# A change to a kernel

A Trainium2 kernel in Tile for eight cores. Each change is traced through the code before it is run; then its result is given, and at the end why.

## The reference

~~~python
import math
import jax
import jax.numpy as jnp
from jax import lax
import numpy as np
D_MODEL = 2048
BATCH = 1
SEQ = 256
DEPTH = 2
N_MIXERS = 2
N_ATTN_LAYERS = (DEPTH + 1) // 2
N_CONV_LAYERS = DEPTH // 2
HEAD_DIM = 128
N_HEADS = D_MODEL // HEAD_DIM
N_KV_HEADS = 4
N_REP = N_HEADS // N_KV_HEADS
IDX_HEADS = 16
IDX_DIM = 64
TOPK_MAX = 256
Q_BLOCK = 128
CONV_WIDTH = 3
FFN_HIDDEN = int(math.ceil(8 * D_MODEL / 3 / 256) * 256)
ROPE_THETA = 10000.0
RMS_EPS = 1e-6
Q_COLS = N_HEADS * HEAD_DIM
KV_COLS = N_KV_HEADS * HEAD_DIM
QI_COLS = IDX_HEADS * IDX_DIM
ATTN_IN_COLS = Q_COLS + 2 * KV_COLS + QI_COLS + IDX_DIM + IDX_HEADS
ATTN_SPLITS = (Q_COLS, Q_COLS + KV_COLS, Q_COLS + 2 * KV_COLS,
               Q_COLS + 2 * KV_COLS + QI_COLS, Q_COLS + 2 * KV_COLS + QI_COLS + IDX_DIM)
kernel_name = "hybrid_dsa_shortconv_swiglu"
def _rmsnorm(x, g):
    xf = x.astype(jnp.float32)
    y = xf * lax.rsqrt(jnp.mean(xf * xf, axis=-1, keepdims=True) + RMS_EPS)
    return (y * g.astype(jnp.float32)).astype(x.dtype)
def _rope_tables(seq_len, dim):
    inv_freq = 1.0 / (ROPE_THETA ** (jnp.arange(0, dim, 2, dtype=jnp.float32) / dim))
    ang = jnp.arange(seq_len, dtype=jnp.float32)[:, None] * inv_freq[None, :]
    return jnp.cos(ang)[None, :, None, :], jnp.sin(ang)[None, :, None, :]
def _rope(x, cos, sin):
    xf = x.astype(jnp.float32)
    x1, x2 = jnp.split(xf, 2, axis=-1)
    out = jnp.concatenate([x1 * cos - x2 * sin, x2 * cos + x1 * sin], axis=-1)
    return out.astype(x.dtype)
def _dsa_mixer(h, w_in, q_norm, k_norm, w_out):
    B, S, _ = h.shape
    proj = h @ w_in
    q, k, v, qi, ki, wi = jnp.split(proj, ATTN_SPLITS, axis=-1)
    q = q.reshape(B, S, N_HEADS, HEAD_DIM)
    k = k.reshape(B, S, N_KV_HEADS, HEAD_DIM)
    v = v.reshape(B, S, N_KV_HEADS, HEAD_DIM)
    qi = qi.reshape(B, S, IDX_HEADS, IDX_DIM)
    ki = ki.reshape(B, S, 1, IDX_DIM)
    cos_h, sin_h = _rope_tables(S, HEAD_DIM)
    cos_i, sin_i = _rope_tables(S, IDX_DIM)
    q = _rope(_rmsnorm(q, q_norm), cos_h, sin_h)
    k = _rope(_rmsnorm(k, k_norm), cos_h, sin_h)
    qi = _rope(qi, cos_i, sin_i)
    ki = _rope(ki, cos_i, sin_i)[:, :, 0, :]
    wi = wi * (IDX_HEADS ** -0.5 * IDX_DIM ** -0.5)
    topk = min(TOPK_MAX, S // 4)
    key_pos = jnp.arange(S)
    batch_idx = jnp.arange(B)[:, None, None]
    scale = HEAD_DIM ** -0.5
    def block(qb):
        start = qb * Q_BLOCK
        tq = start + jnp.arange(Q_BLOCK)
        qi_b = lax.dynamic_slice_in_dim(qi, start, Q_BLOCK, axis=1)
        wi_b = lax.dynamic_slice_in_dim(wi, start, Q_BLOCK, axis=1)
        q_b = lax.dynamic_slice_in_dim(q, start, Q_BLOCK, axis=1)
        rel = jax.nn.relu(jnp.einsum('bqhd,bsd->bqhs', qi_b, ki).astype(jnp.float32))
        idx_score = jnp.einsum('bqhs,bqh->bqs', rel, wi_b.astype(jnp.float32))
        causal = key_pos[None, None, :] <= tq[None, :, None]
        idx_score = jnp.where(causal, idx_score, -jnp.inf)
        _, sel = lax.top_k(idx_score, topk)
        k_sel = k[batch_idx, sel]
        v_sel = v[batch_idx, sel]
        q_g = q_b.reshape(B, Q_BLOCK, N_KV_HEADS, N_REP, HEAD_DIM)
        logits = jnp.einsum('bqgrd,bqkgd->bqgrk', q_g, k_sel).astype(jnp.float32) * scale
        valid = (sel <= tq[None, :, None])[:, :, None, None, :]
        p = jax.nn.softmax(jnp.where(valid, logits, -jnp.inf), axis=-1).astype(v.dtype)
        o = jnp.einsum('bqgrk,bqkgd->bqgrd', p, v_sel)
        return o.reshape(B, Q_BLOCK, N_HEADS * HEAD_DIM)
    o = lax.map(block, jnp.arange(S // Q_BLOCK))
    o = jnp.transpose(o, (1, 0, 2, 3)).reshape(B, S, N_HEADS * HEAD_DIM)
    return o @ w_out
def _shortconv_mixer(h, w_in, conv_w, w_out):
    proj = h @ w_in
    b_gate, c_gate, u = jnp.split(proj, 3, axis=-1)
    z = c_gate * u
    zp = jnp.pad(z, ((0, 0), (CONV_WIDTH - 1, 0), (0, 0)))
    y = conv_w[0] * zp[:, :-2] + conv_w[1] * zp[:, 1:-1] + conv_w[2] * zp[:, 2:]
    return (b_gate * y) @ w_out
def _swiglu(h, w_gate, w_up, w_down):
    return (jax.nn.silu(h @ w_gate) * (h @ w_up)) @ w_down
def setup_float32(seed: int = 0) -> dict:
    key = jax.random.key(0)
    ks = jax.random.split(key, 16)
    f32 = jnp.float32
    def w(k, shape, fan_in):
        return jax.random.normal(k, shape, f32) * (fan_in ** -0.5)
    def gain(k, shape):
        return 1.0 + 0.02 * jax.random.normal(k, shape, f32)
    na, nc = N_ATTN_LAYERS, N_CONV_LAYERS
    return {
        "x": jax.random.normal(ks[0], (BATCH, SEQ, D_MODEL), f32),
        "attn_norm": gain(ks[1], (na, D_MODEL)),
        "attn_w_in": w(ks[2], (na, D_MODEL, ATTN_IN_COLS), D_MODEL),
        "attn_q_norm": gain(ks[3], (na, HEAD_DIM)),
        "attn_k_norm": gain(ks[4], (na, HEAD_DIM)),
        "attn_w_out": w(ks[5], (na, N_HEADS * HEAD_DIM, D_MODEL), N_HEADS * HEAD_DIM),
        "conv_norm": gain(ks[6], (nc, D_MODEL)),
        "conv_w_in": w(ks[7], (nc, D_MODEL, 3 * D_MODEL), D_MODEL),
        "conv_w": w(ks[8], (nc, CONV_WIDTH, D_MODEL), CONV_WIDTH),
        "conv_w_out": w(ks[9], (nc, D_MODEL, D_MODEL), D_MODEL),
        "ffn_norm": gain(ks[10], (DEPTH, D_MODEL)),
        "ffn_w_gate": w(ks[11], (DEPTH, D_MODEL, FFN_HIDDEN), D_MODEL),
        "ffn_w_up": w(ks[12], (DEPTH, D_MODEL, FFN_HIDDEN), D_MODEL),
        "ffn_w_down": w(ks[13], (DEPTH, FFN_HIDDEN, D_MODEL), FFN_HIDDEN),
    }
def reference_float32(x, attn_norm, attn_w_in, attn_q_norm, attn_k_norm, attn_w_out,
              conv_norm, conv_w_in, conv_w, conv_w_out,
              ffn_norm, ffn_w_gate, ffn_w_up, ffn_w_down):
    for i in range(DEPTH):
        j = i // N_MIXERS
        if i % N_MIXERS == 0:
            x = x + _dsa_mixer(_rmsnorm(x, attn_norm[j]), attn_w_in[j], attn_q_norm[j],
                               attn_k_norm[j], attn_w_out[j])
        else:
            x = x + _shortconv_mixer(_rmsnorm(x, conv_norm[j]), conv_w_in[j], conv_w[j], conv_w_out[j])
        x = x + _swiglu(_rmsnorm(x, ffn_norm[i]), ffn_w_gate[i], ffn_w_up[i], ffn_w_down[i])
    return x
_drawn_inputs = setup_float32
def setup_float32(seed=0):
    import zlib
    import numpy as np
    out = dict(_drawn_inputs(seed))
    spreads = {}
    factors = {'attn_q_norm': 8.0, 'attn_k_norm': 8.0, 'conv_norm': 2.828, 'ffn_norm': 3.277}
    for name, (base, spread) in spreads.items():
        noise = np.random.default_rng([zlib.crc32(name.encode()), seed]).standard_normal(out[name].shape)
        drawn = base * np.exp(spread * noise) if base else spread * noise
        out[name] = jnp.asarray(drawn.astype(out[name].dtype))
    for name, factor in factors.items():
        out[name] = (out[name] * factor).astype(out[name].dtype)
    return out
def setup_inputs():
    return {k: jnp.asarray(v).astype(jnp.bfloat16) for k, v in setup_float32(0).items()}
def reference(**inputs):
    out = reference_float32(**{k: v.astype(jnp.float32) for k, v in inputs.items()})
    return jax.tree.map(lambda v: v.astype(jnp.bfloat16), out)
~~~

## The kernel

This version passes the check below.

~~~python
import numpy as np
import concourse.bass as bass
from concourse import mybir
BF = mybir.dt.bfloat16
F32 = mybir.dt.float32
ACT = mybir.ActivationFunctionType
OP = mybir.AluOpType
AX = mybir.AxisListType
G8 = [list(range(8))]
ALL = ("core_a", "core_b", "hbm")
NEG = -1.0e30
EPS = 1e-6
def input_shard_spec():
    return {
        "attn_w_out": (None, None, ALL),
        "conv_w": (None, None, ALL),
        "conv_norm": (None, ALL),
        "conv_w_out": (None, None, ALL),
        "ffn_norm": (None, ALL),
        "ffn_w_gate": (None, None, ALL),
        "ffn_w_up": (None, None, ALL),
        "ffn_w_down": (None, None, ALL),
    }
def _tables():
    def cs(dim):
        inv = 1.0 / (np.float32(10000.0) ** (np.arange(0, dim, 2, dtype=np.float32) / np.float32(dim)))
        ang = np.arange(256, dtype=np.float32)[:, None] * inv[None, :].astype(np.float32)
        return np.cos(ang).astype(np.float32), np.sin(ang).astype(np.float32)
    ch, sh = cs(128)
    ci, si = cs(64)
    tab = np.concatenate([ch, sh, ci, -si, si], axis=1)
    return np.ascontiguousarray(tab.reshape(2, 128, 224).transpose(1, 0, 2)).astype(np.float32)
def kernel(tc, ins, outs):
    nc = tc.nc
    out = outs[0]
    sync = mybir.DependencyInfo(mybir.DependencyClass.Sync, mybir.DependencyReason.DATA)
    pid = nc.sync.partition_id()
    grp = pid // 2
    wdmas = []
    ncoll = [0]
    def coll(outs_, ins_, pattern, kind, inc=16, **kw):
        ncoll[0] += 1
        with tc.collective(replica_groups=G8, shared_outs=[outs_], sems=1, stream=f"c{ncoll[0] % 12}") as cc:
            cc.remote_dma_broadcast_einops(outs_, ins_, remote_sem=cc.sems[0], **{kind: pattern}, **kw)
            cc.wait_inc(cc.sems[0], inc, acquire=[outs_])
    def wload(dst, src, depth=3, slow=False):
        d = nc.sync.dma_start(out=dst, in_=src, allow_slow_non_contiguous=True) if slow else \
            nc.sync.dma_start(out=dst, in_=src)
        if len(wdmas) >= depth:
            tc.add_manual_dep(d.ins, wdmas[-depth].ins.name, sync, reason="throttle")
        wdmas.append(d)
        return d
    with (
        tc.sbuf_pool(name="const", bufs=1) as cp,
        tc.sbuf_pool(name="wts", bufs=1) as wp,
        tc.sbuf_pool(name="act", bufs=1) as ap,
        tc.psum_pool(name="psum", bufs=1) as pp,
        tc.manual_schedule(engines={mybir.EngineType.PE, mybir.EngineType.Activation, mybir.EngineType.DVE}),
    ):
        def ps(tag, bufs, dtype=F32, name=None):
            n = 512 if dtype == F32 else 1024
            return pp.tile([128, n], dtype, tag=tag, bufs=bufs, name=name or tag)
        tab_d = nc.inline_tensor(_tables(), name="ropetab")
        wsel_d = nc.inline_tensor(np.ascontiguousarray(np.broadcast_to(np.eye(16, dtype=np.float32), (128, 16, 16))),
                                  name="headpick")
        idn_d = nc.inline_tensor(np.eye(128, dtype=np.float32), name="identity")
        fill = cp.tile([128, 512], BF, name="fill")
        nc.vector.memset(fill[:], 0.0)
        gains = cp.tile([28, 128], BF, name="gains")
        nc.scalar.dma_start(out=gains[0:16, :], in_=ins["attn_norm"][0].rearrange("(k p) -> k p", p=128))
        ident_b = cp.tile([128, 128], BF, name="ident_b")
        ident_f = cp.tile([128, 128], F32, name="ident_f")
        nc.scalar.dma_start(out=ident_f[:], in_=idn_d[:])
        ones_f = cp.tile([128, 128], F32, name="ones_f")
        nc.vector.memset(ones_f[:], 1.0)
        pfill = pp.tile([128, 512], F32, name="pfill")
        def keep_warm(n, after=None):
            for _ in range(n):
                i = nc.tensor.matmul(pfill[:], lhsT=fill[:, 0:128], rhs=fill[:], start=True, stop=True)
                if after is not None:
                    tc.add_manual_dep(i.ins, after.ins.name, sync, reason="pace")
        keep_warm(8)
        caus_b = cp.tile([128, 128], BF, name="caus_b")
        nc.gpsimd.memset(caus_b[:], 0.0)
        nc.gpsimd.affine_select(out=caus_b[:], in_=caus_b[:], pattern=[[-1, 128]], compare_op=OP.is_ge,
                                fill=NEG, base=0, channel_multiplier=1)
        nc.vector.tensor_copy(ident_b[:], ident_f[:])
        mhalf = cp.tile([128, 3], F32, name="mhalf")
        nc.vector.memset(mhalf[:], -0.5)
        warm = cp.tile([128, 4], F32, name="warm")
        nc.scalar.activation(warm[:, 0:3], mhalf[:], ACT.Exp)
        wsend = cp.tile([128, 2], BF, name="wsend")
        nc.vector.memset(wsend[:], 0.0)
        wrecv = cp.tile([128, 8, 2], BF, name="wrecv")
        coll(wrecv[:], wsend[:], "R p f -> S p R f", "repeat")
        gT = cp.tile([128, 28], F32, name="gT")
        agf = gT[:, 0:16]
        fg = gT[:, 16:20].rearrange("p (l j) -> p l j", l=2)
        cg = gT[:, 20:22]
        cwf = gT[:, 22:28].rearrange("p (w j) -> p w j", w=3)
        m_t = [cp.tile([128, 6, 128], BF, name=f"m{t}") for t in range(2)]
        wo = wp.tile([128, 16, 256], BF, name="wo")
        def gu_tiles(layer, cs=range(8)):
            return ([wp.tile([128, 2, 768], BF, tag="gua", bufs=8, name=f"gua{layer}_{c}") for c in cs],
                    [wp.tile([128, 2, 704], BF, tag="gub", bufs=8, name=f"gub{layer}_{c}") for c in cs])
        def dn_tiles(layer):
            return ([wp.tile([128, 5, 256], BF, tag="dn", bufs=8, name=f"dn{layer}_{r}") for r in range(8)],
                    wp.tile([128, 4, 256], BF, tag="dnx", bufs=1, name=f"dnx{layer}"))
        def load_gu(layer, tiles):
            for half, a, b, u in ((0, 0, 384, 384), (1, 384, 704, 384)):
                for c in range(8):
                    for o, w in ((0, "ffn_w_gate"), (u, "ffn_w_up")):
                        wload(tiles[half][c][:, :, o:o + b - a],
                              ins[w][layer, c * 256:(c + 1) * 256, a:b].rearrange("(k p) f -> p k f", p=128), 4)
        def load_dn(layer, tiles):
            full, rest = tiles
            w = ins["ffn_w_down"][layer]
            for r in range(8):
                d = nc.sync.dma_start(out=rest[16 * r:16 * r + 16],
                                      in_=w[r * 704 + 640:(r + 1) * 704, :].rearrange("(j p) f -> p j f", p=16))
                if r == 0:
                    tc.add_manual_dep(d.ins, wdmas[-4].ins.name, sync, reason="throttle")
            for r in range(8):
                wload(full[r][:], w[r * 704:r * 704 + 640, :].rearrange("(i p) f -> p i f", p=128), 2 + layer)
        xres = ap.tile([128, 2, 256], F32, name="xres")
        def newton_rsqrt(v, n, tagp, pool):
            I32 = mybir.dt.int32
            k = 0.703952253
            y = pool.tile([128, n], F32, tag=tagp + "y", bufs=2, name="nry")
            a = pool.tile([128, n], F32, tag=tagp + "a", bufs=2, name="nra")
            hv = pool.tile([128, n], F32, tag=tagp + "h", bufs=2, name="nrh")
            nc.vector.tensor_scalar(y[:].bitcast(I32), v.bitcast(I32), 1, None, OP.logical_shift_right)
            nc.vector.tensor_scalar(y[:].bitcast(I32), y[:].bitcast(I32), -1.0, float(0x5F1FFFF9), OP.mult, OP.add)
            nc.vector.tensor_scalar(hv[:], v, 0.5 * k * k, None, OP.mult)
            for w, c in ((v, 2.38924456), (hv[:], 1.5)):
                nc.vector.scalar_tensor_tensor(a[:], y[:], y[:, 0:1], w, OP.mult, OP.mult)
                nc.vector.scalar_tensor_tensor(y[:], a[:], c, y[:], OP.subtract, OP.mult)
            return y, k
        def proj_out(w, src, t, mid=None):
            p = ps("mm", 2)
            for j in range(2):
                for kt in range(16):
                    nc.tensor.matmul(p[:, j * 128:(j + 1) * 128], lhsT=w[:, kt, j * 128:(j + 1) * 128],
                                     rhs=src[:, kt // 2, (kt % 2) * 128:(kt % 2) * 128 + 128],
                                     start=(kt == 0), stop=(kt == 15))
                if j == 0 and mid:
                    mid()
            xr = xres[:, :, t * 128:(t + 1) * 128]
            nc.vector.tensor_tensor(xr, p[:, 0:256].rearrange("p (j f) -> p j f", j=2), xr, OP.add)
        def xpre(gain, t):
            xr = xres[:, :, t * 128:(t + 1) * 128]
            msg = ap.tile([128, 258], BF, tag="msg", bufs=2, name="msg")
            sq = ap.tile([128, 2, 128], F32, tag="sq", bufs=1, name="sq")
            nc.scalar.activation(sq[:], xr, ACT.Square)
            for j in range(2):
                nc.vector.tensor_scalar(msg[:, j * 128:(j + 1) * 128], xr[:, j], gain[:, j:j + 1], None, OP.mult)
            return msg, sq
        def xgo(msg, sq):
            p = ps("tp", 2)
            for j in range(2):
                nc.tensor.matmul(p[:, 0:1], lhsT=sq[:, j], rhs=ones_f[:, 0:1], start=(j == 0), stop=(j == 1))
            nc.vector.tensor_copy(msg[:, 256:257], p[:, 0:1])
            nc.vector.tensor_tensor(msg[:, 257:258], p[:, 0:1], msg[:, 256:257], OP.subtract)
            ev = ap.tile([128, 8, 258], BF, tag="xg", bufs=2, name="xg")
            coll(ev[:], msg[:], "R p f -> S p R f", "repeat")
            return ev
        def xstat(ev):
            ss = ap.tile([128, 1], F32, tag="ss", bufs=2, name="ss")
            nc.vector.tensor_reduce(ss[:], ev[:, :, 256:258], AX.XY, OP.add)
            nc.vector.tensor_scalar(ss[:], ss[:], 1.0 / 2048, EPS, OP.mult, OP.add)
            ry, c = newton_rsqrt(ss[:], 1, "nc", ap)
            dg = ap.tile([128, 128], F32, tag="dg", bufs=2, name="dg")
            nc.vector.tensor_scalar(dg[:], ident_f[:], ry[:, 0:1], c, OP.mult, OP.mult)
            return dg
        def xbc(dg):
            pb = ps("tp", 2)
            nc.tensor.matmul(pb[:, 0:128], lhsT=ones_f[:], rhs=dg[:], start=True, stop=True)
            rsb = ap.tile([128, 128], F32, tag="rsb", bufs=2, name="rsb")
            nc.vector.tensor_copy(rsb[:], pb[:, 0:128])
            return rsb
        def mmk(p, w_of, ev):
            for kt in range(16):
                nc.tensor.matmul(p, lhsT=w_of(kt), rhs=ev[:, kt // 2, (kt % 2) * 128:(kt % 2) * 128 + 128],
                                 start=(kt == 0), stop=(kt == 15))
        def hid_mm(gu, ev, i, mid=None):
            p = ps("acc", 3)
            half, c0 = (0, i * 128) if i < 3 else (1, (i - 3) * 128)
            if i < 5:
                for j in range(2):
                    mmk(p[:, j * 128:(j + 1) * 128],
                        lambda kt: gu[half][kt // 2][:, kt % 2, j * 384 + c0:j * 384 + c0 + 128], ev)
                    if j == 0 and mid:
                        mid()
            else:
                mmk(p[:, 0:128], lambda kt: gu[1][kt // 2][:, kt % 2, 256:384], ev)
            return p
        def hid_act(p, rsb, m, i):
            gs = ap.tile([128, 2, 128], F32, tag="gs", bufs=3, name="gs")
            sl = ap.tile([128, 128], F32, tag="sl", bufs=2, name="sl")
            if i < 5:
                rb = rsb[:].unsqueeze(1).broadcast_to([128, 2, 128])
                nc.vector.tensor_tensor(gs[:], p[:, 0:256].rearrange("p (j f) -> p j f", j=2), rb, OP.mult)
                nc.scalar.activation(sl[:], gs[:, 0], ACT.Silu)
                nc.vector.tensor_tensor(m[:, i], sl[:], gs[:, 1], OP.mult)
            else:
                nc.vector.tensor_tensor(gs[:, 0], p[:, 0:128], rsb[:], OP.mult)
                nc.scalar.activation(sl[64:128], gs[0:64, 0], ACT.Silu)
                nc.vector.tensor_tensor(m[64:128, 5], sl[64:128], gs[64:128, 0], OP.mult)
        def tail_cols(gu):
            for c in range(8):
                nc.vector.tensor_copy(gu[1][c][:, :, 320:384], gu[1][c][:, :, 640:704])
        def hid_head(gu, ev, m, dg):
            rsb = []
            h0 = hid_mm(gu, ev, 0)
            h1 = hid_mm(gu, ev, 1, lambda: rsb.append(xbc(dg)))
            hid_act(h0, rsb[0], m, 0)
            hid_act(h1, rsb[0], m, 1)
            return rsb[0]
        oT = [None, None]
        e = [None, None]
        with tc.sbuf_pool(name="attn", bufs=1) as tp:
            xt = [tp.tile([128, 2048], BF, name=f"xt{t}") for t in range(2)]
            xhi = tp.tile([128, 16, 256], BF, name="xhi")
            xlo = tp.tile([128, 16, 256], BF, name="xlo")
            widx = tp.tile([128, 16, 208], BF, name="widx")
            wqkv = tp.tile([128, 16, 512], BF, name="wqkv")
            wi_r = ins["attn_w_in"][0].rearrange("(k p) c -> p k c", p=128)
            for h in range(2):
                for t in range(2):
                    nc.sync.dma_start(out=xt[t][:, h * 1024:(h + 1) * 1024],
                                      in_=ins["x"][0, t * 128:(t + 1) * 128, h * 1024:(h + 1) * 1024])
                kk = slice(8 * h, 8 * h + 8)
                wload(widx[:, kk, 0:128], wi_r[:, kk, bass.ds(pid * 128 + 3072, 128)], 4)
                wload(widx[:, kk, 128:208], wi_r[:, kk, 4096:4176], 4)
            wsel = tp.tile([128, 2, 16], F32, name="wsel")
            wload(wsel[:], wsel_d[:, bass.ds(pid * 2, 2)], 6)
            tabi = tp.tile([128, 2, 96], F32, name="tabi")
            wload(tabi[:], tab_d[:, :, 128:224], 6)
            tabh = tp.tile([128, 2, 128], F32, name="tabh")
            wload(tabh[:], tab_d[:, :, 0:128], 6)
            qkn = tp.tile([128, 2, 128], BF, name="qkn")
            wload(qkn[:, 0], ins["attn_q_norm"][0:1, :].broadcast_to([128, 128]), 6)
            wload(qkn[:, 1], ins["attn_k_norm"][0:1, :].broadcast_to([128, 128]), 6)
            wv_loads = []
            for h in range(4):
                kk = slice(4 * h, 4 * h + 4)
                wload(wqkv[:, kk, 0:256], wi_r[:, kk, bass.ds(pid * 256, 256)], 4)
                wload(wqkv[:, kk, 256:384], wi_r[:, kk, bass.ds(grp * 128 + 2048, 128)], 4)
            for h in range(4):
                kk = slice(4 * h, 4 * h + 4)
                wv_loads.append(wload(wqkv[:, kk, 384:512], wi_r[:, kk, bass.ds(grp * 128 + 2560, 128)], 4))
            xsh = tp.tile([128, 2, 256], BF, name="xsh")
            wload(xsh[:], ins["x"][0][:, bass.ds(pid * 256, 256)].rearrange("(t p) f -> p t f", p=128), 4)
            nc.sync.dma_start(out=gains[16:20, :], in_=ins["ffn_norm"].rearrange("l (j p) -> (l j) p", p=128))
            nc.sync.dma_start(out=gains[20:22, :], in_=ins["conv_norm"][0].rearrange("(j p) -> j p", p=128))
            nc.sync.dma_start(out=gains[22:28, :], in_=ins["conv_w"][0].rearrange("w (j p) -> (w j) p", p=128))
            for h in range(4):
                wload(wo[:, 4 * h:4 * h + 4],
                      ins["attn_w_out"][0, h * 512:(h + 1) * 512].rearrange("(k p) f -> p k f", p=128), 4)
            gu0 = gu_tiles(0)
            dn0 = dn_tiles(0)
            load_gu(0, gu0)
            load_dn(0, dn0)
            causal = tp.tile([128, 2, 256], F32, name="causal")
            nc.gpsimd.memset(causal[:], 0.0)
            for t in range(2):
                nc.gpsimd.affine_select(out=causal[:, t], in_=causal[:, t], pattern=[[-1, 256]], compare_op=OP.is_ge,
                                        fill=NEG, base=t * 128, channel_multiplier=1)
            sel = tp.tile([128, 16], F32, name="sel")
            nc.vector.tensor_reduce(sel[:], ident_f[:].rearrange("q (r p) -> q p r", p=16), AX.X, OP.add)
            pg = ps("acc", 3, BF)
            nc.tensor.transpose(pg[:, 0:16], gains[0:16, :], ident_b[0:16, 0:16])
            nc.vector.tensor_copy(gT[:, 0:16], pg[:, 0:16])
            pidx = [ps("acc", 3, name=f"pidx{t}") for t in range(2)]
            ms = tp.tile([128, 2], F32, name="ms")
            rs = tp.tile([128, 2], F32, name="rs")
            msn = tp.tile([128, 2], F32, name="msn")
            emsn = tp.tile([128, 2], F32, name="emsn")
            rsk = tp.tile([16, 2, 128], F32, name="rsk")
            pows = []
            def stats(t):
                nc.scalar.activation(xt[t][:], xt[t][:], ACT.Square, accum_out=ms[:, t:t + 1])
                nc.vector.tensor_scalar(msn[:, t:t + 1], ms[:, t:t + 1], 1.0 / 2048, EPS, OP.mult, OP.add)
                pows.append(nc.gpsimd.tensor_tensor(rs[:, t:t + 1], msn[:, t:t + 1], mhalf[:, 0:1], OP.pow))
            def stats_diag(t):
                nc.vector.tensor_scalar(emsn[:, t:t + 1], msn[:, t:t + 1], EPS, None, OP.mult)
                dg = ap.tile([128, 128], F32, tag="dg", bufs=2, name="dg")
                nc.vector.tensor_scalar(dg[:], ident_f[:], rs[:, t:t + 1], None, OP.mult)
                return dg
            def stats_row(t, dg):
                pb = ps("tp", 2)
                nc.tensor.matmul(pb[0:16, 0:128], lhsT=ones_f[:, 0:16], rhs=dg[:], start=True, stop=True)
                nc.scalar.copy(rsk[:, t], pb[0:16, 0:128])
            def idx_mm(c, ts=(0, 1)):
                for kt in range(2 * c, 2 * c + 2):
                    for t in ts:
                        for i, xs in enumerate((xhi, xlo)):
                            nc.tensor.matmul(pidx[t][:, 0:208], lhsT=xs[:, kt, t * 128:(t + 1) * 128], rhs=widx[:, kt],
                                             start=(kt == 0 and i == 0), stop=(kt == 15 and i == 1))
            def split_t(c):
                p = ps(("tp", "mm")[c % 2], 2, BF)
                pv = p[:, 0:512].rearrange("p (k t f) -> p k t f", k=2, t=2)
                for k in range(2):
                    kt = c * 2 + k
                    for t in range(2):
                        nc.tensor.transpose(pv[:, k, t], xt[t][:, kt * 128:(kt + 1) * 128], ident_b[:])
                for k in range(2):
                    kt = c * 2 + k
                    nc.scalar.activation(xhi[:, kt], p[:, k * 256:(k + 1) * 256], ACT.Copy, scale=agf[:, kt:kt + 1])
                for k in range(2):
                    kt = c * 2 + k
                    nc.vector.scalar_tensor_tensor(xlo[:, kt], p[:, k * 256:(k + 1) * 256], agf[:, kt:kt + 1], xhi[:, kt],
                                                   OP.mult, OP.subtract)
            for c in range(4):
                split_t(c)
            keep_warm(4)
            idx_mm(0)
            idx_mm(1)
            for c in range(4, 8):
                split_t(c)
            for c in range(2, 6):
                idx_mm(c)
            for t in range(2):
                idx_mm(6, (t,))
                idx_mm(7, (t,))
            qiT = tp.tile([128, 256], F32, name="qiT")
            kiT = tp.tile([128, 256], F32, name="kiT")
            pqkv = [ps("acc", 3, name=f"pqkv{t}") for t in range(2)]
            qT = tp.tile([128, 2, 256], F32, name="qT")
            kT = tp.tile([128, 256], F32, name="kT")
            vv = tp.tile([128, 2, 128], BF, name="vv")
            wio, sc, rl, sca = [], [], [], []
            for t in range(2):
                n = 128 * (t + 1)
                wio.append(tp.tile([128, 2], F32, name=f"wio{t}"))
                sc.append(tp.tile([128, n], F32, name=f"sc{t}"))
                rl.append(tp.tile([128, 2, n], F32, name=f"rl{t}"))
                sca.append(tp.tile([128, n], F32, name=f"sca{t}"))
            def qk_mm(t, k0, k1):
                for kt in range(k0, k1):
                    for xs in (xhi, xlo):
                        nc.tensor.matmul(pqkv[t][:, 0:384], lhsT=xs[:, kt, t * 128:(t + 1) * 128], rhs=wqkv[:, kt, 0:384],
                                         start=(kt == 0 and xs is xhi), stop=(kt == 15 and xs is xlo))
            def v_mm(t):
                pv = ps("tp", 2)
                for kt in range(16):
                    nc.tensor.matmul(pv[:, 0:128], lhsT=xhi[:, kt, t * 128:(t + 1) * 128], rhs=wqkv[:, kt, 384:512],
                                     start=(kt == 0), stop=(kt == 15))
                nc.scalar.activation(vv[:, t], pv[:, 0:128], ACT.Copy, scale=rs[:, t:t + 1])
            def idx_rope(t):
                ri = tp.tile([128, 3, 64], F32, tag="ri", bufs=2, name="ri")
                r2 = tp.tile([128, 3, 64], F32, tag="r2", bufs=2, name="r2")
                pv = pidx[t][:, 0:192].rearrange("p (h f) -> p h f", h=3)
                cosb = tabi[:, t, 0:32].unsqueeze(1).broadcast_to([128, 6, 32])
                nc.vector.tensor_tensor(ri[:].rearrange("p h (a f) -> p (h a) f", a=2),
                                        pidx[t][:, 0:192].rearrange("p (h f) -> p h f", f=32), cosb, OP.mult)
                nsin = tabi[:, t, 32:64].unsqueeze(1).broadcast_to([128, 3, 32])
                psin = tabi[:, t, 64:96].unsqueeze(1).broadcast_to([128, 3, 32])
                nc.vector.tensor_tensor(r2[:, :, 0:32], pv[:, :, 32:64], nsin, OP.mult)
                nc.vector.tensor_tensor(r2[:, :, 32:64], pv[:, :, 0:32], psin, OP.mult)
                nc.vector.tensor_tensor(ri[:], ri[:], r2[:], OP.add)
                rk = tp.tile([128, 2, 64], F32, tag="rk", bufs=2, name="rk")
                nc.vector.tensor_copy(rk[:], ri[:, 2:3].broadcast_to([128, 2, 64]))
                wj = tp.tile([128, 2, 16], F32, tag="wj", bufs=2, name="wj")
                nc.vector.tensor_tensor(wj[:], pidx[t][:, 192:208].unsqueeze(1).broadcast_to([128, 2, 16]), wsel[:], OP.mult)
                nc.vector.tensor_reduce(wio[t][:], wj[:], AX.X, OP.add)
                return ri, rk
            def idx_tr(t, ri, rk):
                pt, pk = ps("mm", 2), ps("tp", 2)
                nc.tensor.transpose(pk[:, 0:128], rk[:].rearrange("p h f -> p (h f)"), ident_f[:])
                nc.tensor.transpose(pt[:, 0:128], ri[:, 0:2].rearrange("p h f -> p (h f)"), ident_f[:])
                nc.scalar.copy(kiT[:, t * 128:(t + 1) * 128], pk[:, 0:128])
                nc.scalar.copy(qiT[:, t * 128:(t + 1) * 128], pt[:, 0:128])
            def idx_scores(t):
                n = 128 * (t + 1)
                for h in range(2):
                    pscr = ps(("tp", "mm")[h], 2)
                    nc.tensor.matmul(pscr[:, 0:n], lhsT=qiT[64 * h:64 * h + 64, t * 128:(t + 1) * 128],
                                     rhs=kiT[64 * h:64 * h + 64, 0:n], start=True, stop=True)
                    nc.scalar.activation(rl[t][:, h], pscr[:, 0:n], ACT.Relu)
                nc.vector.scalar_tensor_tensor(sc[t][:], rl[t][:, 0], wio[t][:, 0:1], causal[:, t, 0:n], OP.mult, OP.add)
                i = nc.vector.scalar_tensor_tensor(sc[t][:], rl[t][:, 1], wio[t][:, 1:2], sc[t][:], OP.mult, OP.add)
                if t == 0:
                    tc.add_manual_dep(wv_loads[0].ins, i.ins.name, sync, reason="exchange first")
                coll(sca[t][:], sc[t][:], "R (S p) f -> S (R p) f", "rearrange")
            reds = [tp.tile([16, 128 * (t + 1)], F32, name=f"red{t}") for t in range(2)]
            def topk_mm(t):
                n = 128 * (t + 1)
                prs = ps("mm", 2)
                nc.tensor.matmul(prs[0:16, 0:n], lhsT=sel[:], rhs=sca[t][:], start=True, stop=True)
                return prs
            def topk_red(t, prs):
                n = 128 * (t + 1)
                nc.vector.tensor_tensor(reds[t][:], prs[0:16, 0:n], rsk[:, 0:t + 1].rearrange("p a f -> p (a f)"), OP.mult)
            def topk(t):
                n = 128 * (t + 1)
                red = reds[t]
                for r in range(8):
                    src = red[:]
                    m8 = tp.tile([16, 8], F32, tag="m8", bufs=2, name="m8")
                    nc.vector.max(m8[:], src)
                    mr = nc.vector.match_replace(red[:], m8[:], src, -3.0e38)
                    yield
                mloc = tp.tile([16, n], BF, name=f"mloc{t}")
                nc.vector.tensor_scalar(mloc[:], red[:], -2.0e38, NEG, OP.is_gt, OP.mult)
                mall = tp.tile([128, n], BF, name=f"mall{t}")
                coll(mall[:], mloc[:], "R p f -> S (R p) f", "repeat")
                masks[t] = mall
                yield
            masks = [None, None]
            plvs = [None, None]
            def rope(t):
                n = 128 * (t + 1)
                pq = pqkv[t]
                qss = tp.tile([128, 3], F32, tag="qss", bufs=2, name="qss")
                jq = tp.tile([128, 3, 128], F32, tag="jq", bufs=1, name="jq")
                for h in range(3):
                    nc.scalar.activation(jq[:, h], pq[:, h * 128:(h + 1) * 128], ACT.Square, accum_out=qss[:, h:h + 1])
                yield
                rstd = tp.tile([128, 3], F32, tag="rstd", bufs=2, name="rstd")
                nc.vector.tensor_scalar(qss[:], qss[:], 1.0 / 128, emsn[:, t:t + 1], OP.mult, OP.add)
                nc.gpsimd.tensor_tensor(rstd[:], qss[:], mhalf[:], OP.pow)
                rq = tp.tile([128, 3, 2, 64], F32, tag="rq", bufs=2, name="rq")
                r2 = tp.tile([128, 3, 2, 64], F32, tag="rq2", bufs=1, name="rq2")
                pv = pq[:, 0:384].rearrange("p (h a f) -> p h a f", h=3, a=2)
                nc.vector.tensor_tensor(rq[:], pv, gt[:, t, :, 0:2], OP.mult)
                yield
                nc.vector.tensor_tensor(r2[:, :, 0], pv[:, :, 1], gt[:, t, :, 2], OP.mult)
                nc.vector.tensor_tensor(r2[:, :, 1], pv[:, :, 0], gt[:, t, :, 3], OP.mult)
                yield
                nc.vector.tensor_tensor(rq[:], rq[:], r2[:], OP.add)
                rqs = tp.tile([128, 3, 128], F32, tag="rqs", bufs=2, name="rqs")
                for h in range(3):
                    nc.scalar.activation(rqs[:, h], rq[:, h].rearrange("p a f -> p (a f)"), ACT.Copy, scale=rstd[:, h:h + 1])
                yield
                pt = ps("mm", 2)
                for h in range(3):
                    nc.tensor.transpose(pt[:, h * 128:(h + 1) * 128], rqs[:, h], ident_f[:])
                nc.scalar.copy(kT[:, t * 128:(t + 1) * 128], pt[:, 256:384])
                nc.scalar.copy(qT[:, :, t * 128:(t + 1) * 128], pt[:, 0:256].rearrange("p (h f) -> p h f", h=2))
                yield
                pl = ps("acc", 3)
                plv = pl[:].rearrange("p (h f) -> p h f", h=2)
                for h in range(2):
                    nc.tensor.matmul(plv[:, h, 0:n], lhsT=qT[:, h, t * 128:(t + 1) * 128], rhs=kT[:, 0:n],
                                     start=(h == 0), stop=False, skip_group_check=True)
                    nc.tensor.matmul(plv[:, h, t * 128:n], lhsT=ident_b[:], rhs=caus_b[:], start=False, stop=False,
                                     skip_group_check=True)
                plvs[t] = plv
                yield
            def softmax(t):
                n = 128 * (t + 1)
                plv = plvs[t]
                for h in range(2):
                    nc.tensor.matmul(plv[:, h, 0:n], lhsT=ident_b[:], rhs=masks[t][:], start=False, stop=(h == 1),
                                     skip_group_check=True)
                nmx = tp.tile([128, 6], F32, tag="nmx", bufs=2, name="nmx")
                nc.vector.tensor_reduce(nmx[:, 0:2], plv[:, :, 0:n], AX.X, OP.max, negate=True)
                pe = tp.tile([128, 2, 256], BF, tag="pe", bufs=2, name="pe")
                for h in range(2):
                    nc.scalar.activation(pe[:, h, 0:n], plv[:, h, 0:n], ACT.Exp, bias=nmx[:, h:h + 1],
                                         accum_out=nmx[:, 2 + h:3 + h])
                yield
                nc.vector.reciprocal(nmx[:, 4:6], nmx[:, 2:4])
                pT = tp.tile([128, t + 1, 2, 128], BF, name=f"pT{t}")
                p = ps("tp", 2, BF)
                pb = tp.tile([128, 2, 256], BF, tag="pb", bufs=2, name="pb")
                for h in range(2):
                    nc.vector.tensor_scalar(pb[:, h, 0:n], pe[:, h, 0:n], nmx[:, 4 + h:5 + h], None, OP.mult)
                    for k in range(t + 1):
                        nc.tensor.transpose(p[:, (2 * k + h) * 128:(2 * k + h + 1) * 128], pb[:, h, k * 128:(k + 1) * 128],
                                            ident_b[:])
                nc.scalar.copy(pT[:].rearrange("p k h f -> p (k h f)"), p[:, 0:2 * n])
                yield
                po = ps("mm", 2)
                for k in range(t + 1):
                    nc.tensor.matmul(po[:, 0:256], lhsT=vv[:, k], rhs=pT[:, k].rearrange("p h f -> p (h f)"),
                                     start=(k == 0), stop=(k == t))
                om = ap.tile([128, 256], BF, tag="om", bufs=2, name="om")
                nc.scalar.copy(om[:], po[:, 0:256])
                ev = ap.tile([128, 8, 256], BF, tag="og", bufs=2, name="og")
                coll(ev[:], om[:], "R p f -> S p R f", "repeat")
                oT[t] = ev
                yield
            stats(0)
            qkx = tp.tile([128, 2, 2, 128], F32, name="qkx")
            for g, sg in ((0, 1.0), (1, -1.0)):
                for a, f in ((0, float(128 ** -0.5)), (1, 1.0)):
                    nc.scalar.activation(qkx[:, g, a], qkn[:, a], ACT.Copy, scale=sg * f)
            gt = tp.tile([128, 2, 3, 4, 64], F32, name="gt")
            def rope_tables(t):
                for h, a in ((0, 0), (1, 0), (2, 1)):
                    cos, sin = tabh[:, t, 0:64], tabh[:, t, 64:128]
                    nc.gpsimd.tensor_tensor(gt[:, t, h, 0:2], cos.unsqueeze(1).broadcast_to([128, 2, 64]),
                                            qkx[:, 0, a].rearrange("p (c f) -> p c f", c=2), OP.mult)
                    nc.gpsimd.tensor_tensor(gt[:, t, h, 2], sin, qkx[:, 1, a, 64:128], OP.mult)
                    nc.gpsimd.tensor_tensor(gt[:, t, h, 3], sin, qkx[:, 0, a, 0:64], OP.mult)
            rope_tables(0)
            keep_warm(2)
            rr0 = idx_rope(0)
            idx_tr(0, *rr0)
            rr1 = idx_rope(1)
            qk_mm(0, 0, 1)
            idx_scores(0)
            dg0 = stats_diag(0)
            qk_mm(0, 1, 2)
            idx_tr(1, *rr1)
            qk_mm(0, 2, 4)
            idx_scores(1)
            stats_row(0, dg0)
            stats(1)
            rope_tables(1)
            qk_mm(0, 4, 7)
            topk_red(0, topk_mm(0))
            k0, k1 = topk(0), topk(1)
            r0, r1 = rope(0), rope(1)
            s0, s1 = softmax(0), softmax(1)
            qk_mm(0, 7, 16)
            next(k0), next(k0), next(k0)
            dg1 = stats_diag(1)
            next(k0)
            next(r0)
            stats_row(1, dg1)
            prs1 = topk_mm(1)
            next(k0), next(k0)
            next(r0), next(k0), next(r0), next(k0), next(k0)
            v_mm(0)
            pg2 = ps("mm", 2, BF)
            nc.tensor.transpose(pg2[:, 0:28], gains[:, :], ident_b[0:28, 0:28])
            nc.scalar.copy(gT[:, 16:28], pg2[:, 16:28])
            for j in range(2):
                p = ps("tp", 2, BF)
                for t in range(2):
                    nc.tensor.transpose(p[:, t * 128:(t + 1) * 128], xsh[:, t, j * 128:(j + 1) * 128], ident_b[:])
                nc.scalar.copy(xres[:, j], p[:, 0:256])
            next(r0)
            topk_red(1, prs1)
            next(k1)
            qk_mm(1, 0, 6)
            next(r0)
            qk_mm(1, 6, 8)
            next(r0)
            next(k1)
            next(s0)
            next(k1)
            qk_mm(1, 8, 12)
            next(s0)
            qk_mm(1, 12, 13)
            next(s0)
            qk_mm(1, 13, 16)
            next(r1)
            next(k1), next(k1), next(k1), next(k1)
            next(r1), next(r1), next(r1)
            next(k1), next(k1)
            v_mm(1)
            keep_warm(5)
            proj_out(wo, oT[0], 0)
            xm = xpre(fg[:, 0], 0)
            next(r1)
            e[0] = xgo(*xm)
            next(r1)
            next(s1)
            keep_warm(4)
            h0 = hid_mm(gu0, e[0], 0, lambda: next(s1))
            dga = xstat(e[0])
            rsb = []
            next(s1)
            h1 = hid_mm(gu0, e[0], 1, lambda: rsb.append(xbc(dga)))
            rsba = rsb[0]
            hid_act(h0, rsba, m_t[0], 0)
            hid_act(h1, rsba, m_t[0], 1)
        with tc.sbuf_pool(name="tail", bufs=1, reuse_waits="tile") as qp:
            def send5(m):
                g = qp.tile([128, 4, 128], BF, tag="mg5", bufs=2, name="mg5")
                coll(g[:], m[64:128, 5], "R (j p) f -> S (R p) j f", "repeat", sizes={"j": 4})
                return g
            def sendm(m, a, b):
                g = qp.tile([128, 8, b - a, 128], BF, tag=f"mg{a}", bufs=2, name=f"mg{a}")
                coll(g[:], m[:, a:b], "R p i f -> S p R i f", "repeat")
                return g
            def ktiles(dn, g5, ga, gb):
                full, rest = dn
                for g, i0, n in ((ga, 0, 3), (None, 0, 0), (gb, 3, 2)):
                    if g is None:
                        for j in range(4):
                            yield rest[:, j], g5[:, j]
                    for i in range(n):
                        for r in range(8):
                            yield full[r][:, i0 + i], g[:, r, i]
            def down(dn, g, t):
                p = ps("mm", 2)
                for i, (w, h) in enumerate(ktiles(dn, *g)):
                    for j in range(2):
                        nc.tensor.matmul(p[:, j * 128:(j + 1) * 128], lhsT=w[:, j * 128:(j + 1) * 128], rhs=h,
                                         start=(i == 0 and j == 0), stop=(i == 43 and j == 1), skip_group_check=True)
                xr = xres[:, :, t * 128:(t + 1) * 128]
                nc.vector.tensor_tensor(xr, p[:, 0:256].rearrange("p (j f) -> p j f", j=2), xr, OP.add)
            def down_tok(dn, g, a, b):
                p = ps("mm", 2)
                for i, (w, h) in enumerate(ktiles(dn, *g)):
                    nc.tensor.matmul(p[:, 0:b - a], lhsT=h, rhs=w[:, a:b], start=(i == 0), stop=(i == 43))
                return p
            def hid(gu, ev, rsb, m, i):
                hid_act(hid_mm(gu, ev, i), rsb, m, i)
            ci = [qp.tile([128, 4, 3, 256], BF, name=f"ci{c}") for c in range(4)]
            ci_r = ins["conv_w_in"][0].rearrange("(k p) c -> p k c", p=128)
            for c in range(4):
                for j in range(3):
                    wload(ci[c][:, :, j], ci_r[:, 4 * c:4 * c + 4, bass.ds(pid * 256 + 2048 * j, 256)])
            co = qp.tile([128, 16, 256], BF, name="co")
            for h in range(2):
                wload(co[:, 8 * h:8 * h + 8],
                      ins["conv_w_out"][0, h * 1024:(h + 1) * 1024].rearrange("(k p) f -> p k f", p=128))
            gr = gu_tiles(1, range(4, 8))
            gu1 = ([qp.tile([128, 2, 768], BF, name=f"gua1_{c}") for c in range(4)] + gr[0],
                   [qp.tile([128, 2, 704], BF, name=f"gub1_{c}") for c in range(4)] + gr[1])
            load_gu(1, gu1)
            dn1 = dn_tiles(1)
            load_dn(1, dn1)
            z = qp.tile([128, 2, 258], F32, name="z")
            nc.gpsimd.memset(z[:, :, 0:2], 0.0)
            ma, mb = m_t
            hid(gu0, e[0], rsba, ma, 2)
            gaa = sendm(ma, 0, 3)
            tail_cols(gu0)
            proj_out(wo, oT[1], 1)
            x = xpre(fg[:, 0], 1)
            h = hid_mm(gu0, e[0], 3)
            e[1] = xgo(*x)
            hid_act(h, rsba, ma, 3)
            hid(gu0, e[0], rsba, ma, 5)
            g5a = send5(ma)
            h = hid_mm(gu0, e[0], 4)
            dgb = xstat(e[1])
            hid_act(h, rsba, ma, 4)
            gba = sendm(ma, 3, 5)
            rsbb = hid_head(gu0, e[1], mb, dgb)
            hid(gu0, e[1], rsbb, mb, 2)
            gab = sendm(mb, 0, 3)
            down(dn0, (g5a, gaa, gba), 0)
            x = xpre(cg, 0)
            h = hid_mm(gu0, e[1], 5)
            e[0] = xgo(*x)
            hid_act(h, rsbb, mb, 5)
            g5b = send5(mb)
            hid(gu0, e[1], rsbb, mb, 3)
            h = hid_mm(gu0, e[1], 4)
            dga = xstat(e[0])
            hid_act(h, rsbb, mb, 4)
            gbb = sendm(mb, 3, 5)
            bys = [None, None]
            def conv_cu(ev, t, j, mid=None):
                p = ps("acc", 3)
                for a in range(2):
                    mmk(p[:, a * 128:(a + 1) * 128],
                        lambda kt: ci[kt // 4][:, kt % 4, 1 + a, j * 128:(j + 1) * 128], ev)
                    if a == 0 and mid:
                        mid()
                return p
            def conv_z(p, rsb, t, j):
                rb = rsb[:].unsqueeze(1).broadcast_to([128, 2, 128])
                cu = ap.tile([128, 2, 128], F32, tag="gs", bufs=3, name="cu")
                nc.vector.tensor_tensor(cu[:], p[:, 0:256].rearrange("p (j f) -> p j f", j=2), rb, OP.mult)
                nc.vector.tensor_tensor(z[:, j, 2 + t * 128:2 + (t + 1) * 128], cu[:, 0], cu[:, 1], OP.mult)
            def conv_y(y, t, j):
                zz = z[:, j, t * 128:t * 128 + 130]
                nc.vector.tensor_scalar(y[:, j], zz[:, 0:128], cwf[:, 0, j:j + 1], None, OP.mult)
                nc.vector.scalar_tensor_tensor(y[:, j], zz[:, 1:129], cwf[:, 1, j:j + 1], y[:, j], OP.mult, OP.add)
                nc.vector.scalar_tensor_tensor(y[:, j], zz[:, 2:130], cwf[:, 2, j:j + 1], y[:, j], OP.mult, OP.add)
            def conv(ev, t, dg, late=False, mid=None):
                y = qp.tile([128, 2, 128], F32, tag="y", bufs=2, name="y")
                p0 = conv_cu(ev, t, 0)
                rs_ = []
                if not late:
                    rs_.append(xbc(dg))
                p1 = conv_cu(ev, t, 1, (lambda: rs_.append(xbc(dg))) if late else None)
                rsb = rs_[0]
                conv_z(p0, rsb, t, 0)
                conv_y(y, t, 0)
                conv_z(p1, rsb, t, 1)
                conv_y(y, t, 1)
                p = ps("acc", 3)
                for j in range(2):
                    mmk(p[:, j * 128:(j + 1) * 128], lambda kt: ci[kt // 4][:, kt % 4, 0, j * 128:(j + 1) * 128], ev)
                if mid:
                    mid()
                rb = rsb[:].unsqueeze(1).broadcast_to([128, 2, 128])
                bb = ap.tile([128, 2, 128], F32, tag="gs", bufs=3, name="bb")
                nc.vector.tensor_tensor(bb[:], p[:, 0:256].rearrange("p (j f) -> p j f", j=2), rb, OP.mult)
                by = ap.tile([128, 256], BF, tag="om", bufs=2, name="by")
                nc.vector.tensor_tensor(by[:].rearrange("p (j f) -> p j f", j=2), bb[:], y[:], OP.mult)
                bg = ap.tile([128, 8, 256], BF, tag="og", bufs=2, name="bg")
                coll(bg[:], by[:], "R p f -> S p R f", "repeat")
                return bg
            xtok = [None, None]
            def tok(t):
                p = ps("tp", 2)
                for j in range(2):
                    nc.tensor.transpose(p[:, j * 128:(j + 1) * 128], xres[:, j, t * 128:(t + 1) * 128], ident_f[:])
                xtok[t] = qp.tile([128, 256], F32, name=f"xk{t}")
                nc.scalar.copy(xtok[t][:], p[:, 0:256])
            bys[0] = conv(e[0], 0, dga)
            down(dn0, (g5b, gab, gbb), 1)
            x1 = xpre(cg, 1)
            def go1():
                e[1] = xgo(*x1)
            proj_out(co, bys[0], 0, go1)
            x = xpre(fg[:, 1], 0)
            keep_warm(3)
            e[0] = xgo(*x)
            dgb = xstat(e[1])
            dgs = []
            bys[1] = conv(e[1], 1, dgb, True, lambda: dgs.append(xstat(e[0])))
            dga = dgs[0]
            def store(p, t, a, b):
                fm = ap.tile([128, 256], BF, tag="om", bufs=2, name="fm")
                nc.vector.tensor_tensor(fm[:, a:b], p[:, 0:b - a], xtok[t][:, a:b], OP.add)
                fo = qp.tile([128, 8, b - a], BF, tag=f"fo{a}{b}", bufs=1, name="fo")
                coll(fo[:], fm[:, a:b], "R p f -> S p R f", "repeat")
                nc.scalar.dma_start(out=out[0, t * 128:(t + 1) * 128, :].rearrange("p (r f) -> p r f", r=8)[:, :, a:b],
                                    in_=fo[:])
            rsba = hid_head(gu1, e[0], ma, dga)
            hid(gu1, e[0], rsba, ma, 2)
            gaa = sendm(ma, 0, 3)
            proj_out(co, bys[1], 1)
            x = xpre(fg[:, 1], 1)
            tail_cols(gu1)
            h = hid_mm(gu1, e[0], 3)
            e[1] = xgo(*x)
            hid_act(h, rsba, ma, 3)
            hid(gu1, e[0], rsba, ma, 5)
            g5a = send5(ma)
            tok(0)
            tok(1)
            h = hid_mm(gu1, e[0], 4)
            dgb = xstat(e[1])
            hid_act(h, rsba, ma, 4)
            gba = sendm(ma, 3, 5)
            rsbb = hid_head(gu1, e[1], mb, dgb)
            hid(gu1, e[1], rsbb, mb, 2)
            gab = sendm(mb, 0, 3)
            hid(gu1, e[1], rsbb, mb, 5)
            g5b = send5(mb)
            hid(gu1, e[1], rsbb, mb, 3)
            hid(gu1, e[1], rsbb, mb, 4)
            gbb = sendm(mb, 3, 5)
            store(down_tok(dn1, (g5a, gaa, gba), 0, 256), 0, 0, 256)
            for a in (0, 128):
                store(down_tok(dn1, (g5b, gab, gbb), a, a + 128), 1, a, a + 128)
~~~

## The check

Each version is built for the chip and then run in the instruction-level simulator with its race detector on. The run must end, and the outputs must be finite and agree with the reference within bounds. A version can fail by a data race, a semaphore race, a deadlock, NaN or inf, wrong values, a read of memory that it has not written, or a refusal by the build. The simulator fills memory that was never written with NaN and refuses most reads of bytes that still belong to an earlier tile. Tile gives a tile its slot at its first write; tiles of one tag take their slots in the order in which the code first writes them, while other ready work may be reordered; a deadlock over slots is found when the kernel is built.

## Change 1, to the kernel above

~~~diff
--- before.py
+++ after.py
@@ -73,6 +73,8 @@
         nc.scalar.dma_start(out=ident_f[:], in_=idn_d[:])
         ones_f = cp.tile([128, 128], F32, name="ones_f")
         nc.vector.memset(ones_f[:], 1.0)
+        ones_b = cp.tile([128, 1], BF, name="ones_b")
+        nc.vector.memset(ones_b[:], 1.0)
         pfill = pp.tile([128, 512], F32, name="pfill")
         def keep_warm(n, after=None):
             for _ in range(n):
@@ -111,7 +113,7 @@
                 for c in range(8):
                     for o, w in ((0, "ffn_w_gate"), (u, "ffn_w_up")):
                         wload(tiles[half][c][:, :, o:o + b - a],
-                              ins[w][layer, c * 256:(c + 1) * 256, a:b].rearrange("(k p) f -> p k f", p=128), 4)
+                              ins[w][layer, c * 256:(c + 1) * 256, a:b].rearrange("(k p) f -> p k f", p=128), 3 if layer == 0 and half else 4)
         def load_dn(layer, tiles):
             full, rest = tiles
             w = ins["ffn_w_down"][layer]
@@ -149,24 +151,23 @@
             nc.vector.tensor_tensor(xr, p[:, 0:256].rearrange("p (j f) -> p j f", j=2), xr, OP.add)
         def xpre(gain, t):
             xr = xres[:, :, t * 128:(t + 1) * 128]
-            msg = ap.tile([128, 258], BF, tag="msg", bufs=2, name="msg")
-            sq = ap.tile([128, 2, 128], F32, tag="sq", bufs=1, name="sq")
+            msg = ap.tile([128, 129], F32, tag="msg", bufs=2, name="msg")
+            sq = ap.tile([128, 2, 128], BF, tag="sq", bufs=1, name="sq")
             nc.scalar.activation(sq[:], xr, ACT.Square)
             for j in range(2):
-                nc.vector.tensor_scalar(msg[:, j * 128:(j + 1) * 128], xr[:, j], gain[:, j:j + 1], None, OP.mult)
+                nc.vector.tensor_scalar(msg[:].bitcast(BF)[:, j * 128:(j + 1) * 128], xr[:, j], gain[:, j:j + 1], None, OP.mult)
             return msg, sq
         def xgo(msg, sq):
             p = ps("tp", 2)
             for j in range(2):
-                nc.tensor.matmul(p[:, 0:1], lhsT=sq[:, j], rhs=ones_f[:, 0:1], start=(j == 0), stop=(j == 1))
-            nc.vector.tensor_copy(msg[:, 256:257], p[:, 0:1])
-            nc.vector.tensor_tensor(msg[:, 257:258], p[:, 0:1], msg[:, 256:257], OP.subtract)
-            ev = ap.tile([128, 8, 258], BF, tag="xg", bufs=2, name="xg")
+                nc.tensor.matmul(p[:, 0:1], lhsT=sq[:, j], rhs=ones_b[:], start=(j == 0), stop=(j == 1))
+            nc.vector.tensor_copy(msg[:, 128:129], p[:, 0:1])
+            ev = ap.tile([128, 8, 129], F32, tag="xg", bufs=2, name="xg")
             coll(ev[:], msg[:], "R p f -> S p R f", "repeat")
-            return ev
+            return ev[:].bitcast(BF)
         def xstat(ev):
             ss = ap.tile([128, 1], F32, tag="ss", bufs=2, name="ss")
-            nc.vector.tensor_reduce(ss[:], ev[:, :, 256:258], AX.XY, OP.add)
+            nc.vector.tensor_reduce(ss[:], ev.bitcast(F32)[:, :, 128:129], AX.XY, OP.add)
             nc.vector.tensor_scalar(ss[:], ss[:], 1.0 / 2048, EPS, OP.mult, OP.add)
             ry, c = newton_rsqrt(ss[:], 1, "nc", ap)
             dg = ap.tile([128, 128], F32, tag="dg", bufs=2, name="dg")
~~~

### Trace

1. Hunks in order.
 - Hunk 1 adds `ones_b`, a `[128, 1]` bf16 tile in pool `const`, with a DVE memset to 1.0.
 - Hunk 2 changes the throttle depth in `load_gu` from 4 to `3 if layer == 0 and half else 4`; this touches only manual edges between weight DMAs on the SP queue.
 - Hunk 3, `xpre`: `msg` goes from `[128, 258]` bf16 to `[128, 129]` F32, `sq` from F32 to bf16, and the gain products go through `msg[:].bitcast(BF)`.
 - Hunk 3, `xgo`: the matmul takes `sq` and `ones_b`, both bf16. One fp32 copy to `msg[:, 128:129]` replaces a copy and a subtract. `ev` becomes `[128, 8, 129]` F32 under tag `xg`, and a bf16 view is returned.
 - Hunk 3, `xstat`: the reduce reads `ev.bitcast(F32)[:, :, 128:129]`.

2. `ones_b`. Its writer is `nc.vector.memset(ones_b[:], 1.0)`, traced right after the `ones_f` memset and long before the first `xgo`. Its only reader is `rhs=ones_b[:]` on PE. Tile records the write and the later read of the same tile and orders them with a semaphore. The pool has `bufs=1`, and the default tag is the variable name, which no other tile in `const` uses. The value 1.0 is exact in bf16. Its address is aligned for a 2-byte type at any slot start.

3. Space. `ones_b` adds two bytes plus padding in `const`. `sq` shrinks from 2·128·4 = 1024 to 512 bytes at `bufs=1`. `msg` was 258·2 = 516 bytes and is 129·4 = 516. `xg` was 8·258·2 = 4128 bytes per slot and is 8·129·4 = 4128. The net change is negative, so no sum is needed.

4. Throttle: can depth 3 close a cycle? In `wload` the edge is `tc.add_manual_dep(d.ins, wdmas[-depth].ins.name, ...)`, taken before `wdmas.append(d)`, so the named DMA was always created earlier.
 - For layer 0, half 0, the value of `half` is 0, the conditional gives 4, and nothing changes.
 - For half 1, c = 0, gate: the edge goes to the third-last load, which is half 0, c = 6, up. For c = 4 and later the third-last is within half 1. For c = 7, up, it is c = 6, up.
 - Layer 1 keeps 4 in both halves.

 Every edge points backwards in creation order. The `wv_loads[0]` edge to the score instruction lies earlier: the score exchange depends on `widx`, `tabi`, `wsel` and the x tiles, whose loads come before `wv_loads`. No gate or up load is needed by that score instruction, so the stricter edges add no path back to it.

5. `load_dn` after the change: `wdmas[-4]` at r = 0 is still an earlier gate/up load, and the `full` loads use depth 2 for layer 0. The length of `wdmas` does not change, so those indices name the same DMAs. Each edge is of class Sync on an existing DMA, and the Trainium skill's DMA page says that a full completion count means landed data. This place closes as a scheduling matter only.

6. `xpre` under the new layout. `nc.scalar.activation(sq[:], xr, ACT.Square)` reads F32 `xres` and writes bf16 to SBUF; this is not a PSUM write, so the 4-byte rule for PSUM does not apply. The products go to bf16 columns 0..127 for j = 0 and 128..255 for j = 1, bytes 0..255 and 256..511 of each row. In F32 terms these are columns 0..63 and 64..127. F32 column 128 is bytes 512..515, untouched here. Does the bitcast change the column count? An F32 row of 129 with unit step reads as 258 bf16 elements, so both slices are inside it. The builder's bitcast code is not printed; the equal-size `bitcast(I32)` is, and the last dimension is contiguous here.

7. `xgo` matmul. `lhsT=sq[:, j]` is `[128, 128]` bf16 and `rhs=ones_b[:]` is `[128, 1]` bf16, so the two operand dtypes agree. K = 128 and the output is `p[:, 0:1]`, F32 in PSUM, 128 partitions by one column. `start=(j == 0)` and `stop=(j == 1)` form one group of two in its own `tp` bank. Accumulation is in fp32, so no low-precision accumulation arises. Had `ones_f` stayed, dtypes would have mixed; the new tile removes that.

8. Who writes the whole message before it is sent? Bytes 0..511 come from `xpre`, and bytes 512..515 from `nc.vector.tensor_copy(msg[:, 128:129], p[:, 0:1])`. The copy reads one PSUM input and writes F32 to SBUF at byte 512, a multiple of 4. All 516 bytes are written before `coll(ev[:], msg[:], ...)`, whose source is the same tile, so the products written through the view must be seen as accesses of that tile; the view is of `msg[:]` itself. The removed `OP.subtract` wrote bf16 column 257, whose bytes are now the upper half of the fp32 value, covered by the copy. No byte is left unwritten.

9. Does sending bf16 pairs as F32 change bits or make a NaN? The transfer has F32 on both sides, so there is no cast. A pair seen as F32 takes its exponent from the higher bf16 half, finite when that product is finite. The pattern `"R p f -> S p R f"` with f = 129 gives 8 blocks of 516 bytes in `ev`, matching `[128, 8, 129]`. One collective per `xgo` remains, with unchanged `inc`, `ncoll` and stream, so waits and increments are as before.

10. Returned view. `ev[:].bitcast(BF)` is `[128, 8, 258]` with row steps of 258 bf16. `mmk` reads `ev[:, kt // 2, (kt % 2) * 128:(kt % 2) * 128 + 128]`.
 - kt = 0 reads block 0, columns 0..127.
 - kt = 7 reads block 3, columns 128..255.
 - kt = 15 reads block 7, columns 128..255.

 None touches columns 256..257, the statistic. `e[0]` and `e[1]` are only indexed or handed to `xstat`, so an access pattern in place of a tile suffices. `proj_out` uses `oT` and `bys` from tag `og`, which are still tiles.

11. `xstat`. `ev.bitcast(F32)` returns to `[128, 8, 129]`, and `[:, :, 128:129]` is `[128, 8, 1]`: one fp32 sum per core. `AX.XY` adds eight values into F32 `ss`; the older form added eight hi/lo pairs. Both mean the sum over 2048 features, so `1.0 / 2048` still fits. Each partition is a token, since the stationary `sq[:, j]` has tokens as its columns. All calls (`xstat(e[0])`, `xstat(e[1])`) receive values from `xgo`.

12. Slot order. `msg` keeps `bufs=2`, and `sq` keeps `bufs=1`: the next `xpre` always follows the previous `xgo` in code. The tightest place is `x1 = xpre(cg, 1)`, then `go1` inside `proj_out`, then `xpre(fg[:, 1], 0)`; the matmul reading `sq` is traced before the next Square. The `xg` first writes happen in the same sequence. No new wait is created on a slot.

13. Precision. Each square is rounded to bf16, relative error at most about 2^-9, with signs varying over 2048 terms, so the mean moves by well under 0.1 percent and the rsqrt by half of that. The transmitted sum is now full fp32 rather than a hi/lo pair. Top-k selection uses `stats` and `pidx`, not `xgo`, so no discrete choice is exposed.

14. Weighing. No fault survives. The riskiest new access is the read through `ev.bitcast(F32)[:, :, 128:129]`; it closes on `nc.vector.tensor_copy(msg[:, 128:129], p[:, 0:1])` and the F32 broadcast of the same 129 columns. The residual doubt is the size-changing bitcast, whose code is not printed. The forecast is a pass.

Verdict before the run: it passes the check (chance of passing: 90 in 100).

### Result

The version passed the check.

## Why change 1 passed

A near version produced NaN or inf:

~~~text
concourse.bass_interp.WorkerFailure: Worker process crashed during simulation: 7 (exit code 1), 8 (exit code 1)
Worker 7 raised bass_rust.NonfiniteError: msg_847 has 1 nan elements, 0.0030281007751937986%
(The other workers' errors are in this exception's `raised`, and on stderr.)
~~~

From that version to this one:

~~~diff
--- before.py
+++ after.py
@@ -152,9 +152,9 @@
         def xpre(gain, t):
             xr = xres[:, :, t * 128:(t + 1) * 128]
-            msg = ap.tile([128, 258], BF, tag="msg", bufs=2, name="msg")
+            msg = ap.tile([128, 129], F32, tag="msg", bufs=2, name="msg")
             sq = ap.tile([128, 2, 128], BF, tag="sq", bufs=1, name="sq")
             nc.scalar.activation(sq[:], xr, ACT.Square)
             for j in range(2):
-                nc.vector.tensor_scalar(msg[:, j * 128:(j + 1) * 128], xr[:, j], gain[:, j:j + 1], None, OP.mult)
+                nc.vector.tensor_scalar(msg[:].bitcast(BF)[:, j * 128:(j + 1) * 128], xr[:, j], gain[:, j:j + 1], None, OP.mult)
             return msg, sq
         def xgo(msg, sq):
@@ -162,11 +162,11 @@
             for j in range(2):
                 nc.tensor.matmul(p[:, 0:1], lhsT=sq[:, j], rhs=ones_b[:], start=(j == 0), stop=(j == 1))
-            nc.vector.tensor_copy(msg[:, 256:258].bitcast(F32), p[:, 0:1])
-            ev = ap.tile([128, 8, 258], BF, tag="xg", bufs=2, name="xg")
+            nc.vector.tensor_copy(msg[:, 128:129], p[:, 0:1])
+            ev = ap.tile([128, 8, 129], F32, tag="xg", bufs=2, name="xg")
             coll(ev[:], msg[:], "R p f -> S p R f", "repeat")
-            return ev
+            return ev[:].bitcast(BF)
         def xstat(ev):
             ss = ap.tile([128, 1], F32, tag="ss", bufs=2, name="ss")
-            nc.vector.tensor_reduce(ss[:], ev[:].bitcast(F32)[:, :, 128:129], AX.XY, OP.add)
+            nc.vector.tensor_reduce(ss[:], ev.bitcast(F32)[:, :, 128:129], AX.XY, OP.add)
             nc.vector.tensor_scalar(ss[:], ss[:], 1.0 / 2048, EPS, OP.mult, OP.add)
             ry, c = newton_rsqrt(ss[:], 1, "nc", ap)
~~~

The place most easily broken is the fp32 sum that shares a message with bf16 products. Its low 16 bits are arbitrary, and read as a bf16 element they can form an all-ones exponent with a non-zero mantissa, which is NaN.

The near version did this: `msg` was `[128, 258]` BF, the sum went in through `msg[:, 256:258].bitcast(F32)`, and the collective read `msg[:]` as bf16. Its message counts 1 NaN in `msg_847`; 128·258 = 33024 elements, and 1/33024 is the printed 0.00302810…%. Likely that element is the sum's low half in column 256: the message names no column. No arithmetic was wrong; the read's dtype was.

Here `msg = ap.tile([128, 129], F32, ...)` and `ev = ap.tile([128, 8, 129], F32, ...)` make the send an F32 access. Column 128 is then the sum itself. Columns 0 to 127 each join two products, and their exponent comes from the upper product, so finite products give finite words. The bf16 view of `ev` is read as bf16 only by `mmk`, whose slices end at column 255. `xstat` reads the sum back as F32. That a NaN among the bf16 elements of `msg` stops the run comes from the message; whether the check goes by the dtype of the access or of the tile is not shown, and for this send both are F32.

On a chip. No chip run of this version is shown, and a pass in the simulator leaves that open.

The trace in hindsight. Step 9 decided it: it asked whether the F32 send could "make a NaN" and closed it by the upper half's exponent; step 10 kept `mmk` off columns 256 and 257. Step 14 ranked the `xstat` read riskiest, though the send's dtype was the nearer risk.

Step 4 is false in "For c = 7, up, it is c = 6, up": the three loads before it are c = 7 gate, c = 6 up, c = 6 gate, so `wdmas[-3]` is c = 6 gate. The edge still points backwards.

Step 13 is false in "relative error at most about 2^-9": bf16 spacing just above 1 is 2^-7, so rounding errs up to about 2^-8.

Step 6 rested on unprinted bitcast code; the pass settles that the halving view builds and that the precision is enough.

To carry over. When an fp32 value is packed beside bf16 data in one message, check under which dtype each send and read sees those bytes: raw fp32 halves read as bf16 can be NaN to the checker, while bf16 pairs read as F32 are finite if the upper product is.
